# A change to a kernel

A Trainium2 kernel in raw Bass for eight cores. Each change is traced through the code before it is run; then its result is given, and at the end why.

## The reference

~~~python
import jax, jax.numpy as jnp
from jax import lax
import numpy as np
D_MODEL = 1024
BATCH = 4
SEQ = 4096
DEPTH = 4
CHUNK = 64
N_MEM = 256
N_BRANCH = 4
GROUPS = 4
GROUP_W = D_MODEL // 8
MIX_W = GROUPS * GROUP_W
SHORT_K = 3
POOL_WINDOWS = (2, 4, 8, 16)
SGU_BLOCK = 128
CONF_K = 31
D_FF = 2816
XA_HEADS = 4
XA_HEAD_DIM = D_MODEL // XA_HEADS
EPS = 1e-6
IN_COLS = 3 * MIX_W + MIX_W + 2 * MIX_W + 2 * MIX_W
IN_SPLITS = (MIX_W, 2 * MIX_W, 3 * MIX_W, 4 * MIX_W, 6 * MIX_W)
kernel_name = "hybrid_gated_conv_pool_sgu_conformer_block"
def rmsnorm(x, g):
    xf = x.astype(jnp.float32)
    y = xf * lax.rsqrt(jnp.mean(xf * xf, axis=-1, keepdims=True) + EPS)
    return (y * g.astype(jnp.float32)).astype(x.dtype)
def layernorm(x, g, b):
    xf = x.astype(jnp.float32)
    mu = jnp.mean(xf, axis=-1, keepdims=True)
    var = jnp.mean(jnp.square(xf - mu), axis=-1, keepdims=True)
    y = (xf - mu) * lax.rsqrt(var + EPS)
    return (y * g.astype(jnp.float32) + b.astype(jnp.float32)).astype(x.dtype)
def causal_depthwise_conv(x, w, b):
    k, c = w.shape
    y = lax.conv_general_dilated(x, w[:, None, :].astype(x.dtype), window_strides=(1,),
                                 padding=[(k - 1, 0)],
                                 dimension_numbers=('NWC', 'WIO', 'NWC'),
                                 feature_group_count=c)
    return y + b
def swiglu(h, w1, w3, w2):
    return (jax.nn.silu(h @ w1) * (h @ w3)) @ w2
def short_conv_mixer(xa, ba, ca, w, b):
    return ba * causal_depthwise_conv(ca * xa, w, b)
def pool_mixer(p, w_grp, scale):
    bsz, s, _ = p.shape
    pg = p.reshape(bsz, s, GROUPS, GROUP_W)
    pos = jnp.arange(1, s + 1, dtype=jnp.float32)
    outs = []
    for gi, win in enumerate(POOL_WINDOWS):
        xg = pg[:, :, gi].astype(jnp.float32)
        cs = jnp.cumsum(xg, axis=1)
        lag = jnp.pad(cs, ((0, 0), (win, 0), (0, 0)))[:, :s]
        mean = (cs - lag) / jnp.minimum(pos, float(win))[None, :, None]
        outs.append(mean - xg)
    pooled = jnp.stack(outs, axis=2).astype(p.dtype)
    mixed = jnp.einsum('bsgc,gcd->bsgd', pooled, w_grp)
    return mixed.reshape(bsz, s, MIX_W) * scale
def sgu_mixer(gc, ln_g, ln_b, ws, bs):
    bsz, s, _ = gc.shape
    gc = jax.nn.gelu(gc)
    u, v = jnp.split(gc, 2, axis=-1)
    v = layernorm(v, ln_g, ln_b)
    cidx = jnp.arange(SGU_BLOCK) // CHUNK
    mask = cidx[None, :] <= cidx[:, None]
    wm = jnp.where(mask[None], ws, jnp.zeros_like(ws))
    vb = v.reshape(bsz, s // SGU_BLOCK, SGU_BLOCK, GROUPS, GROUP_W)
    mixed = jnp.einsum('gij,bnjgc->bnigc', wm, vb) + bs.T[None, None, :, :, None]
    return u * mixed.reshape(bsz, s, MIX_W)
def conformer_conv_mixer(d, w, b, ln_g, ln_b):
    a, gate = jnp.split(d, 2, axis=-1)
    y = causal_depthwise_conv(a * jax.nn.sigmoid(gate), w, b)
    return jax.nn.silu(layernorm(y, ln_g, ln_b))
def memory_cross_attention(h, mem_n, wq, wk, wv, wo):
    bsz, s, _ = h.shape
    q = (h @ wq).reshape(bsz, s, XA_HEADS, XA_HEAD_DIM)
    k = (mem_n @ wk).reshape(bsz, -1, XA_HEADS, XA_HEAD_DIM)
    v = (mem_n @ wv).reshape(bsz, -1, XA_HEADS, XA_HEAD_DIM)
    scores = jnp.einsum('bshd,bmhd->bhsm', q.astype(jnp.float32), k.astype(jnp.float32))
    probs = jax.nn.softmax(scores * (XA_HEAD_DIM ** -0.5), axis=-1).astype(v.dtype)
    o = jnp.einsum('bhsm,bmhd->bshd', probs, v).reshape(bsz, s, D_MODEL)
    return o @ wo
def setup_inputs(seed: int = 0) -> dict:
    key = jax.random.key(seed)
    ks = iter(jax.random.split(key, 64))
    L, D = DEPTH, D_MODEL
    def w(shape, fan_in):
        return jax.random.normal(next(ks), shape, jnp.float32) * (fan_in ** -0.5)
    def gain(shape):
        return 1.0 + 0.05 * jax.random.normal(next(ks), shape, jnp.float32)
    def bias(shape, s=0.02):
        return s * jax.random.normal(next(ks), shape, jnp.float32)
    return {
        'x': jax.random.normal(next(ks), (BATCH, SEQ, D), jnp.float32),
        'mem': jax.random.normal(next(ks), (BATCH, N_MEM, D), jnp.float32),
        'ffn1_pre_g': gain((L, D)),
        'ffn1_post_g': gain((L, D)),
        'ffn1_w1': w((L, D, D_FF), D),
        'ffn1_w3': w((L, D, D_FF), D),
        'ffn1_w2': w((L, D_FF, D), D_FF),
        'mix_pre_g': gain((L, D)),
        'mix_post_g': gain((L, D)),
        'w_in': w((L, D, IN_COLS), D),
        'conv_a_w': w((L, SHORT_K, MIX_W), SHORT_K),
        'conv_a_b': bias((L, MIX_W)),
        'pool_w': w((L, GROUPS, GROUP_W, GROUP_W), GROUP_W),
        'pool_scale': gain((L, MIX_W)),
        'sgu_ln_g': gain((L, MIX_W)),
        'sgu_ln_b': bias((L, MIX_W)),
        'sgu_ws': w((L, GROUPS, SGU_BLOCK, SGU_BLOCK), SGU_BLOCK),
        'sgu_b': 1.0 + bias((L, GROUPS, SGU_BLOCK), 0.05),
        'conv_d_w': w((L, CONF_K, MIX_W), CONF_K),
        'conv_d_b': bias((L, MIX_W)),
        'conv_d_ln_g': gain((L, MIX_W)),
        'conv_d_ln_b': bias((L, MIX_W)),
        'w_branch': w((L, N_BRANCH, MIX_W, D), MIX_W),
        'w_gate': w((L, D, N_BRANCH * D), D),
        'b_gate': bias((L, N_BRANCH * D)),
        'w_o': w((L, D, D), D),
        'xa_pre_g': gain((L, D)),
        'xa_post_g': gain((L, D)),
        'mem_g': gain((L, D)),
        'xa_wq': w((L, D, D), D),
        'xa_wk': w((L, D, D), D),
        'xa_wv': w((L, D, D), D),
        'xa_wo': w((L, D, D), D),
        'ffn2_pre_g': gain((L, D)),
        'ffn2_post_g': gain((L, D)),
        'ffn2_w1': w((L, D, D_FF), D),
        'ffn2_w3': w((L, D, D_FF), D),
        'ffn2_w2': w((L, D_FF, D), D_FF),
    }
def reference(x, mem, ffn1_pre_g, ffn1_post_g, ffn1_w1, ffn1_w3, ffn1_w2,
              mix_pre_g, mix_post_g, w_in, conv_a_w, conv_a_b, pool_w, pool_scale,
              sgu_ln_g, sgu_ln_b, sgu_ws, sgu_b, conv_d_w, conv_d_b, conv_d_ln_g, conv_d_ln_b,
              w_branch, w_gate, b_gate, w_o,
              xa_pre_g, xa_post_g, mem_g, xa_wq, xa_wk, xa_wv, xa_wo,
              ffn2_pre_g, ffn2_post_g, ffn2_w1, ffn2_w3, ffn2_w2):
    bsz, s, _ = x.shape
    for l in range(DEPTH):
        h = rmsnorm(x, ffn1_pre_g[l])
        x = x + 0.5 * rmsnorm(swiglu(h, ffn1_w1[l], ffn1_w3[l], ffn1_w2[l]), ffn1_post_g[l])
        h = rmsnorm(x, mix_pre_g[l])
        z = h @ w_in[l]
        xa, ba, ca, p, gc, d = jnp.split(z, IN_SPLITS, axis=-1)
        y_a = short_conv_mixer(xa, ba, ca, conv_a_w[l], conv_a_b[l]) @ w_branch[l, 0]
        y_b = pool_mixer(p, pool_w[l], pool_scale[l]) @ w_branch[l, 1]
        y_c = sgu_mixer(gc, sgu_ln_g[l], sgu_ln_b[l], sgu_ws[l], sgu_b[l]) @ w_branch[l, 2]
        y_d = conformer_conv_mixer(d, conv_d_w[l], conv_d_b[l], conv_d_ln_g[l],
                                   conv_d_ln_b[l]) @ w_branch[l, 3]
        gates = jax.nn.sigmoid(h @ w_gate[l] + b_gate[l]).reshape(bsz, s, N_BRANCH, D_MODEL)
        merged = (gates[:, :, 0] * y_a + gates[:, :, 1] * y_b
                  + gates[:, :, 2] * y_c + gates[:, :, 3] * y_d)
        x = x + rmsnorm(merged @ w_o[l], mix_post_g[l])
        h = rmsnorm(x, xa_pre_g[l])
        mem_n = rmsnorm(mem, mem_g[l])
        xa_out = memory_cross_attention(h, mem_n, xa_wq[l], xa_wk[l], xa_wv[l], xa_wo[l])
        x = x + rmsnorm(xa_out, xa_post_g[l])
        h = rmsnorm(x, ffn2_pre_g[l])
        x = x + 0.5 * rmsnorm(swiglu(h, ffn2_w1[l], ffn2_w3[l], ffn2_w2[l]), ffn2_post_g[l])
    return x
~~~

## The kernel

This version passes the check below. Parts that the changes do not touch are left out, as marked.

~~~python
import contextlib
import numpy as np
import concourse.bass as bass
import concourse.mybir as mybir
from concourse.bass_utils import run_bass_kernel_spmd
F32 = mybir.dt.float32
BF16 = mybir.dt.bfloat16
I32 = mybir.dt.int32
AF = mybir.ActivationFunctionType
ALU = mybir.AluOpType
AX = mybir.AxisListType
NCORES = 8
# ... lines 13 to 16 left out
HALO = 256
TOK = OWN + HALO
GM = 768
NG = 3
# ... lines 21 to 26 stand in the diff
EPS = 1e-6
SLOT = 2048
NSLOT = 6
GRAN = 64
def rng(g, first):
    return max(g * GM, first), (g + 1) * GM
# ... lines 33 to 46 left out
def _items():
    it = []
    it += [(('f1_13', j), 2048) for j in range(NH)]
    it += [(('f1_2', c, h), 1408) for c in range(8) for h in range(2)]
    it += [('wsT', 512), ('poolw', 512)]
    it += [(('inD', j), 2048) for j in range(4)]
    it += [(('inCu', j), 2048) for j in range(2)]
    it += [(('inCv', j), 2048) for j in range(2)]
    it += [(('inB', j), 2048) for j in range(2)]
# ... lines 56 to 62 stand in the diff
    it += [(('f2_13', j), 2048) for j in range(NH)]
    it += [(('f2_2', c, h), 1408) for c in range(8) for h in range(2)]
    return it
ITEM_OFF = {}
# ... lines 67 to 71 left out
class Ctx:
# ... lines 73 to 115 left out
    def sbuf(self, name, shape, dt):
        self.space[name] = 's'
        return self.stack.enter_context(self.nc.sbuf_tensor(name, list(shape), dt))
# ... lines 119 to 225 left out
    def mm(self, groups):
        reads = []
        writes = []
        for out, pairs in groups:
            writes.append(out)
            for l, r in pairs:
                reads.append(l)
                reads.append(r)
        deps = self._deps(reads, writes)
        self._emit_waits('pe', deps)
        ins = None
        for out, pairs in groups:
            n = len(pairs)
            for i, (l, r) in enumerate(pairs):
                ins = self.nc.tensor.matmul(out, l, r, start=(i == 0), stop=(i == n - 1))
                self.nins += 1
        self.cnt['pe'] += 1
        us = sum(self.free(r) * 0.000417 + 0.0025 for _, pairs in groups for _, r in pairs)
        self.done['pe', self.cnt['pe']] = self._spend('pe', deps, us)
        ins.then_inc(self.sem['pe'], 1)
        self._record('pe', self.cnt['pe'], reads, writes)
# ... lines 247 to 276 left out
    def wait_all(self, e, sems):
        self._emit_waits(e, {s: self.cnt[s] for s in sems if self.cnt[s] > 0})
class Side:
    def __init__(self, k):
# ... lines 281 to 288 stand in the diff
        was, self.busy = self.busy, True
        try:
            t[1] = next(t[0])
        except StopIteration:
            self.tasks.remove(t)
        self.busy = was
    def _ready(self, t, slack):
        if t[1] is None:
            return True
        eng, aps = t[1]
        k = self.k
# ... lines 300 to 305 stand in the diff
            return
        for t in list(self.tasks):
            while t in self.tasks and not (t[2] is not None and t[2] in self.tasks) and self._ready(t, slack):
                self._piece(t)
    def finish(self, t):
        if t is None:
            return
        if t in self.tasks:
            self.finish(t[2])
        while t in self.tasks:
            self._piece(t)
class Buf:
    def __init__(self, t, words):
        self.t = t
        self.words = words
    def f32(self, off, n):
        assert off % 4 == 0 and off // 4 + n <= self.words, (off, n, self.words)
        return self.t[:, off // 4:off // 4 + n]
    def bf16(self, off, n):
        assert off % 4 == 0 and n % 2 == 0 and off // 4 + n // 2 <= self.words, (off, n, self.words)
        return self.t[:, off // 4:off // 4 + n // 2].bitcast(BF16)
def build_program(nlayers=DEPTH):
# ... lines 328 to 336 left out
    with contextlib.ExitStack() as st:
        k = Ctx(nc, st)
        side = Side(k)
# ... lines 340 to 347 left out
        biasT = k.sbuf("biasT", [128, 512], F32)
        wsT = k.sbuf("wsTs", [128, 512], BF16)
        poolw = k.sbuf("poolws", [128, 512], BF16)
        miscc = k.sbuf("misc_s", [128, 65 + 32], F32)
        identb = k.sbuf("identb", [128, 128], BF16)
        onesD = k.sbuf("onesD", [128, 128], BF16)
        ones512 = k.sbuf("ones512", [128, 128], BF16)
        ones1 = k.sbuf("ones1", [128, 128], BF16)
        frA = k.sbuf("frA", [128, 4, 2], F32)
        frB = k.sbuf("frB", [128, 4, 16], F32)
# ... lines 358 to 366 stand in the diff
        psi = {'n': 0, 'w': 0}
        held = []
        def PS(us=1.2):
            side.tick(0.5 * us)
            while len(held) > 4 and not side.busy:
                b = held[0]
                while b in held:
                    side._piece(holder[b])
            while psi['n'] % 8 in held:
                psi['n'] += 1
            i = psi['n'] % 8
            psi['n'] += 1
            return ps[i]
        bank = {p.name: i for i, p in enumerate(ps)}
        holder = {}
        def hold(*banks):
            held.extend(bank[p.name] for p in banks)
# ... lines 384 to 386 left out
        def release(p):
            held.remove(bank[p.name])
        def col(l, name, idx):
            o = COL[name] + idx
            return colt[l % 2][:, o:o + 1]
        def aps(*xs):
            return [x for x in xs if x is not None and not isinstance(x, (int, float))]
        def act(out, in_, func, bias=None, scale=None):
            kw = {}
            if bias is not None:
                kw['bias'] = bias
            if scale is not None:
                kw['scale'] = scale
            us = 0.19 + 0.00077 * k.free(in_) + (0.09 if aps(bias, scale) else 0.0)
            if func not in (AF.Copy, AF.Identity, AF.Square):
                tab = 'e' if func in (AF.Exp, AF.Ln) else func
                us += 1.28 if tab != k.table else 0.0
                k.table = tab
# ... lines 405 to 416 stand in the diff
        def stt(out, in0, scalar, in1, op0, op1):
            k.op('dve', lambda e: e.scalar_tensor_tensor(out=out, in0=in0, scalar=scalar, in1=in1, op0=op0, op1=op1),
                 aps(in0, scalar, in1), [out], dus(out))
        def vcopy(out, in_):
            k.op('dve', lambda e: e.tensor_copy(out=out, in_=in_), [in_], [out], dus(out))
        def vmemset(ap, val):
            k.op('dve', lambda e: e.memset(ap, val), (), [ap])
        def witem(l, name):
            off, ln = ITEM_OFF[name]
            s = psi['w'] % NSLOT
            psi['w'] += 1
            k.dma('pool', ssem[s], slots[s][:, 0:ln], ws_d[l, :, off:off + ln])
            return slots[s][:, 0:ln]
        def units(ap, nu, kc):
            return ap.rearrange("p (u k n) -> p u k n", u=nu, k=kc, n=128)
# ... lines 432 to 436 left out
        xb = [(g * GM + b0, bn) for g in range(NG) for b0, bn in split(GM)]
        for i, (t0, bn) in enumerate(xb):
            k.dma('sp', k.new_sem(f"xl{i}"), xT[:, :, t0:t0 + bn], x_d[:, :, t0:t0 + bn])
        vmemset(onesD[:, :], 1.0 / D)
        vmemset(ones512[:, :], 1.0 / 512)
        vmemset(ones1[:, :], 1.0)
        hmask = miscc[:, 0:1]
        pinv = miscc[:, 1:65].rearrange("p (g t) -> p g t", g=4)
        id32 = miscc[:, 65:97]
# ... lines 446 to 454 stand in the diff
            for c in range(8):
                yield 'a', [srcs[c]]
                act(q[:, c, 0:n], srcs[c], AF.Square)
            yield 'p', [q[:, c, 0:n] for c in range(8)]
            p = PS()
            k.mm([(p[:, 0:n], [(onesD[:, :], q[:, c, 0:n]) for c in range(8)])])
            act(rs[:, 0:n], p[:, 0:n], AF.Ln, bias=EPS, scale=1.0)
            act(rs[:, 0:n], rs[:, 0:n], AF.Exp, scale=-0.5)
        def pre_stats(lo, hi):
            for i, (b0, bn) in enumerate(split(hi - lo)):
# ... lines 465 to 478 left out
        outT = R1.f32(0, 8 * GM).rearrange("p (c t) -> p c t", c=8)
        def epi_block(l, x0, b0, bn, gname, coef, rs):
            yield from rstd_of([outT[:, c, b0:b0 + bn] for c in range(8)], bn, rs)
            for c in range(8):
                o = outT[:, c, b0:b0 + bn]
                xx = xT[:, c, x0:x0 + bn]
                yield 'd', [rs[:, 0:bn]]
                stt(o, o, col(l, gname, c), rs[:, 0:bn], ALU.mult, ALU.mult)
                stt(xx, o, coef, xx, ALU.mult, ALU.add)
        def epilogue(l, lo, hi, gname, coef):
            for i, (b0, bn) in enumerate(split(hi - lo)):
                yield from epi_block(l, lo + b0, b0, bn, gname, coef, rse[i])
# ... lines 491 to 493 left out
        def ffn_phase(l, pfx, pre, post, first, nxt):
            n = 0
            for g in range(NG):
                lo, hi = rng(g, first)
                BL = split(hi - lo)
                for j in range(NH):
                    wu = units(witem(l, (pfx + '_13', j)), 2, 8)
# ... lines 501 to 510 left out
                h_task = None
                if g < NG - 1:
                    h_task = norm_start(prenorm(l, *rng(g + 1, first), pre))
                elif nxt is not None:
                    h_task = norm_start(prenorm(nxt[0], *rng(0, nxt[1]), nxt[2]))
                for c in range(8):
                    w2 = [witem(l, (pfx + '_2', c, h)).rearrange("p (k n) -> p k n", n=128) for h in range(2)]
                    for b0, bn in BL:
                        p = PS(3.6)
                        k.mm([(p[:, 0:bn], [(w2[j // 11][:, j % 11, :], gT[:, j, b0:b0 + bn]) for j in range(NH)])])
# ... lines 521 to 547 stand in the diff
        def mixer_prelude(l):
            off, ln = ITEM_OFF['wsT']
            k.dma('pool', lsem['lwsT'], wsT[:, :], ws_d[l, :, off:off + ln])
# ... lines 551 to 555 left out
            yield 'd', [colt[l % 2][:, :]]
# ... lines 557 to 576 left out
        def mixer_group(l, g, nxt, prelude):
            lo, hi = rng(g, A_IN[l])
            os_, _ = rng(g, A_OUT[l])
# ... lines 580 to 582 left out
            OB = split(n)
            L = FR + n
            def zmm(unit, p0, pn):
                p = PS()
                k.mm([(p[:, 0:pn], [(unit[:, kc, :], hT[:, kc, p0 - lo:p0 - lo + pn]) for kc in range(8)])])
                return p
# ... lines 589 to 596 left out
            def replicate(j):
                r = rep[j]
                k.dma_batch('sp', rsem[j], [(r[32 * s:32 * s + 32, cg, 0:L - 1 - max(s, 3)],
                                             glu[j][32 * cg:32 * cg + 32, s + 1:L - max(s, 3) + s])
                                            for cg in range(4) for s in range(4)], [r[:, :, :]])
            nsg = 0
            for j in range(4):
                wu = units(witem(l, ('inD', j)), 2, 8)
                for b0, bn in zb:
                    p0 = z0 + b0
                    c0 = p0 - (os_ - FR)
                    p = zmm(wu[:, 1], p0, bn)
                    s = sig[nsg % 2]
                    nsg += 1
                    act(s[:, 0:bn], p[:, 0:bn], AF.Sigmoid)
# ... lines 612 to 618 stand in the diff
                for u in range(2):
                    for b0, bn in OB:
                        p = zmm(wu[:, u], os_ + b0, bn)
# ... lines 622 to 629 stand in the diff
                m = len(ts_)
                o = 32 * (i % 2)
                sm = lambda a, b: small[:, o + a:o + b]
                mv = sm(12, 12 + 2 * m)
# ... lines 634 to 645 stand in the diff
                         [sm(6 * q, 6 * q + 6)], [sm(12 + 2 * q, 14 + 2 * q)])
                yield 'd', [mv]
                ts(v, var, EPS, None, ALU.add)
                rsqrt_small(y, v, w)
# ... lines 650 to 658 stand in the diff
                          for c in range(4)])
                    hold(p2)
                    hold_for(chains[i], p2)
                    yield 'd', [p2[:, :]]
                    for c in range(4):
                        z = slice(c * 128, (c + 1) * 128)
                        stt(vt[:, z], p2[:, z], col(l, 'sgu_ln_g', c), biasT[:, z], ALU.mult, ALU.add)
                    release(p2)
                    a = max(os_, t * 128)
                    n_ = (t + 1) * 128 - a
                    f = 128 - n_
# ... lines 670 to 684 stand in the diff
                for b0, bn in OB:
                    p = PS()
                    k.mm_striped(8, [p[32 * c:32 * c + 32, 0:bn] for c in range(4)],
                                 [[wtap[:, j, c, q, :] for c in range(4)] for q in range(8)],
                                 [[r[:, c, 4 * q + b0:4 * q + b0 + bn] for c in range(4)] for q in range(8)])
                    act(yD[:, j, b0:b0 + bn], p[:, 0:bn], AF.Identity, bias=col(l, 'conv_d_b', j))
# ... lines 691 to 698 stand in the diff
                if q % 2 == 0:
                    wb = units(witem(l, ('inB', q // 2)), 2, 8)
                pb_ = pbuf[q % 2]
                for b0, bn in zb:
                    p0 = z0 + b0
# ... lines 704 to 713 stand in the diff
                sh = 1
                while sh < win:
                    f = FR - (win - 2 * sh)
                    tt(oth[:, f:L], cur[:, f:L], cur[:, f - sh:L - sh], ALU.add)
# ... lines 718 to 720 left out
                stt(po, cur[:, FR:L], 1.0 / win, pb_[:, FR:L], ALU.mult, ALU.subtract)
                if g == 0:
                    c = HALO - (os_ - FR)
                    t16 = small[:, 64:80]
                    tt(t16, cur[:, c:c + 16], pinv[:, q, :], ALU.mult)
                    tt(sB[:, q, c - FR:c - FR + 16], t16, pb_[:, c:c + 16], ALU.subtract)
                def fin(q=q):
                    for b0, bn in OB:
                        yield 'p', [sB[:, q, b0:b0 + bn]]
                        p = PS()
# ... lines 731 to 736 stand in the diff
                cx = cxs[j % 2]
                for b0, bn in zb:
                    p0 = z0 + b0
                    c0 = p0 - (os_ - FR)
                    p = zmm(wu[:, 0], p0, bn)
                    xs = xs_[nx % 2]
                    nx += 1
                    act(xs[:, 0:bn], p[:, 0:bn], AF.Copy)
                    p2 = zmm(wu[:, 1], p0, bn)
                    tt(cx[:, c0:c0 + bn], p2[:, 0:bn], xs[:, 0:bn], ALU.mult)
                fringe(cx, 2, frA[:, j, :])
                wu = units(witem(l, ('inAb', j)), 1, 8)
                for bi, (b0, bn) in enumerate(OB):
                    acc = accs[bi]
                    c0 = FR + b0
                    p = zmm(wu[:, 0], os_ + b0, bn)
                    act(acc[:, 0:bn], cx[:, c0:c0 + bn], AF.Identity,
                        scale=col(l, 'conv_a_w', 8 + j), bias=col(l, 'conv_a_b', j))
                    for tap in (1, 0):
                        s0 = c0 - 2 + tap
# ... lines 757 to 838 stand in the diff
        memt = RW.f32(0, 8 * NMEM).rearrange("p (c m) -> p c m", c=8)
        memn = R0.bf16(24576, 8 * NMEM).rearrange("p (c m) -> p c m", c=8)
        msq = R0.bf16(28672, 8 * NMEM).rearrange("p (c m) -> p c m", c=8)
        kT = RM.bf16(0, 8 * NMEM).rearrange("p (c m) -> p c m", c=8)
        vT = RM.bf16(4096, 8 * NMEM).rearrange("p (c m) -> p c m", c=8)
        Am = R0.bf16(0, 8192).rearrange("p (c m) -> p c m", c=8)
        Bm = R0.bf16(16384, 8192).rearrange("p (c d) -> p c d", c=8)
        pT = [RM.bf16(6144 * i, 8 * 384).rearrange("p (c t) -> p c t", c=8) for i in range(2)]
        ptile = [RW.bf16(2048 * i, 1024) for i in range(4)]
        def mem_norm(l):
            k.dma('sp', lsem['lmem'], RW.f32(0, 8 * NMEM), mem_d[:, :])
            yield 'd', [RW.f32(0, 8 * NMEM)]
            if l == 0:
                yield from rstd_of([memt[:, c, :] for c in range(8)], NMEM, mrs[:, :], msq)
            for c in range(8):
                yield 'd', [mrs[:, :]]
                stt(memn[:, c, :], memt[:, c, :], col(l, 'mem_g', c), mrs[:, :], ALU.mult, ALU.mult)
        def evict(i, out, in_):
            if i % 2:
                vcopy(out, in_)
# ... lines 859 to 864 stand in the diff
                    wu = units(witem(l, (nm, h)), 2, 8)
                    p = PS()
                    k.mm([(p[:, u * NMEM:(u + 1) * NMEM], [(wu[:, u, kc, :], memn[:, kc, :]) for kc in range(8)])
# ... lines 868 to 870 left out
            for h in range(4):
                wu = witem(l, ('wqT', h)).rearrange("p (e d) -> p e d", e=2)
                for dc in range(0, 8, 2):
                    p = PS()
# ... lines 875 to 879 left out
            for h in range(4):
                wu = witem(l, ('xo', h)).rearrange("p (e d) -> p e d", e=2)
# ... lines 882 to 888 left out
            def soft(i, p0, p1, tn, dst):
                o = 16 * i
                sm = lambda a, b: small[0:tn, o + a:o + b]
# ... lines 892 to 899 left out
                for h in range(4):
# ... lines 901 to 903 left out
                    act(pt[0:tn, h * 256:(h + 1) * 256], p[0:tn, (h % 2) * 256:(h % 2) * 256 + 256], AF.Exp,
                        bias=sm(4 + h, 5 + h), scale=1.0 / 16.0)
# ... lines 906 to 921 left out
                pp = PS()[:, :].bitcast(BF16).rearrange("p (c t) -> p c t", c=8)
# ... lines 923 to 927 left out
            def scores(n, b):
                g, b0, bn = b
                mine = []
                for t0 in range(0, bn, 128):
                    tn = min(128, bn - t0)
                    i = len(tiles) % 4
                    if len(tiles) >= 4:
                        side.finish(tiles[-4])
                    pp = []
                    for u in range(2):
                        p = PS()
                        k.mm([(p[0:tn, :], [(hT[:, kc, b0 + t0:b0 + t0 + tn], Am[:, kc, u * 512:(u + 1) * 512])
# ... lines 940 to 946 stand in the diff
                return mine
            def product(n, b, mine):
                g, b0, bn = b
                for t in mine:
                    side.finish(t)
                if n >= 2:
                    side.finish(eps[n - 2])
                o0 = (n % 2) * 384
                for c in range(8):
                    p = PS()
# ... lines 957 to 960 left out
            for g in range(NG):
                lo, hi = rng(g, A_OUT[l])
# ... lines 963 to 966 left out
            for n, b in enumerate(blocks):
                g = b[0]
                if n % 2 == 0:
                    side.finish(h_task)
                    h_task = None
# ... lines 972 to 978 left out
                if n % 2:
                    side.finish(st_task)
                    if g < NG - 1:
                        h_task = side.start(pre_apply(l, *rng(g + 1, A_OUT[l]), 'xa_pre'))
                    elif nxt is not None:
                        h_task = side.start(pre_apply(nxt[0], *rng(0, nxt[1]), nxt[2]))
                if before is not None:
                    product(*before)
# ... lines 987 to 992 stand in the diff
        PRE = {'ffn1': 'ffn1_pre', 'mix': 'mix_pre', 'xa': 'xa_pre', 'ffn2': 'ffn2_pre'}
        side.finish(norm_start(prenorm(0, *rng(0, A_IN[0]), 'ffn1_pre')))
        for i, (ph, l, first) in enumerate(phases):
# ... lines 996 to 999 left out
            if ph == 'ffn1':
                ffn_phase(l, 'f1', 'ffn1_pre', 'ffn1_post', first, nxt)
                prelude = side.start(mixer_prelude(l))
# ... lines 1003 to 1010 left out
        for t0, bn in xb:
# ... lines 1012 to 1019 left out
def _unit(W, s, kc):
    return W[:, s * 128:(s + 1) * 128].reshape(kc, 128, 128).transpose(1, 0, 2).reshape(128, kc * 128)
def _wide(W, kc):
    return W.reshape(kc, 128, W.shape[1]).transpose(1, 0, 2).reshape(128, kc * W.shape[1])
def _pack_layer(inp, l):
    f = lambda n: np.asarray(inp[n][l], dtype=np.float32)
    out = np.empty((128, WLEN), np.float32)
    def put(name, arr):
        off, ln = ITEM_OFF[name]
        assert arr.shape == (128, ln), (name, arr.shape, ln)
        out[:, off:off + ln] = arr
    cat = lambda *a: np.concatenate(a, 1)
# ... lines 1032 to 1041 left out
    for j in range(4):
        put(('inAxc', j), cat(cu(j * 128), cu(1024 + j * 128)))
        put(('inAb', j), cu(512 + j * 128))
        put(('inD', j), cat(cu(3072 + j * 128), cu(3584 + j * 128)))
    for j in range(2):
        put(('inB', j), cat(cu(1536 + 2 * j * 128), cu(1536 + (2 * j + 1) * 128)))
        put(('inCu', j), cat(cu(2048 + 2 * j * 128), cu(2048 + (2 * j + 1) * 128)))
        put(('inCv', j), _wide(win[j * 512:(j + 1) * 512, 2560:3072], 4))
    put('poolw', f('pool_w').transpose(1, 0, 2).reshape(128, 512))
    put('wsT', f('sgu_ws').transpose(2, 0, 1).reshape(128, 512))
# ... lines 1052 to 1059 stand in the diff
            put((nm, h), cat(_unit(W, 2 * h, 8), _unit(W, 2 * h + 1, 8)))
    wqT, xo = f('xa_wq').T, f('xa_wo')
    for h in range(4):
        put(('wqT', h), _wide(wqT[h * 256:(h + 1) * 256], 2))
        put(('xo', h), _wide(xo[h * 256:(h + 1) * 256], 2))
    return out
def _pack_cols(inp):
# ... lines 1067 to 1070 left out
    for l in range(DEPTH):
        b = l * NCOL
        def put(name, arr):
            cols[:, b + COL[name]:b + COL[name] + arr.shape[1]] = arr
# ... lines 1075 to 1128 left out
~~~

## The check

Each version is built for the chip and then run in the instruction-level simulator with its race detector on. The run must end, and the outputs must be finite and agree with the reference within bounds. A version can fail by a data race, a semaphore race, a deadlock, NaN or inf, wrong values, a read of memory that it has not written, or a refusal by the build. The simulator fills memory that was never written with NaN and refuses most reads of bytes that still belong to an earlier tile.

## Change 1, to the kernel above

~~~diff
--- before.py
+++ after.py
@@ -21,6 +21,9 @@
 A_IN = [0, 96, 128, 224]
 A_OUT = [96, 128, 224, 256]
 FR = 32
+PAIRS = ((2, 0), (1, 3))
+LAG = 4
+BEHIND = (8.0, 8.0, 4.0, 2.0)
 NMEM = 256
 DFF = 2816
 NH = DFF // 128
@@ -56,7 +59,8 @@
     for j in range(4):
         it += [(('inAxc', j), 2048), (('inAb', j), 1024)]
     for c in range(8):
-        it += [(('gate', c, h), 2048) for h in range(2)] + [(('branch', c), 2048)]
+        for h in range(2):
+            it += [(('gate', c, h), 2048), (('branch', c, h), 1024)]
     it += [(('wo', h), 2048) for h in range(4)]
     for n in ('wk', 'wv', 'wqT', 'xo'):
         it += [((n, h), 2048) for h in range(4)]
@@ -281,8 +285,8 @@
         self.k = k
         self.tasks = []
         self.busy = False
-    def start(self, gen, after=None):
-        t = [gen, None, after]
+    def start(self, gen, after=None, behind=0.0):
+        t = [gen, None, after, behind]
         self.tasks.append(t)
         return t
     def _piece(self, t):
@@ -300,6 +304,7 @@
         now = k.t['pe']
         if k.at(aps) > now + (0.0 if 'p' in eng else slack):
             return False
+        slack += t[3]
         return not (('a' in eng and k.t['act'] > now + slack) or ('d' in eng and k.t['dve'] > now + slack))
     def tick(self, slack=0.6):
         if self.busy:
@@ -358,9 +363,9 @@
         frD = k.sbuf("frD", [128, 4, FR], BF16)
         mrs = k.sbuf("mrs", [128, NMEM], F32)
         small = k.sbuf("small", [128, 96], F32)
-        R0 = Buf(k.sbuf("R0", [128, 34624 // 4], F32), 34624 // 4)
-        RM = Buf(k.sbuf("RM", [128, 12288 // 4], F32), 12288 // 4)
-        R1 = Buf(k.sbuf("R1", [128, 25024 // 4], F32), 25024 // 4)
+        R0 = Buf(k.sbuf("R0", [128, 34688 // 4], F32), 34688 // 4)
+        RM = Buf(k.sbuf("RM", [128, 12544 // 4], F32), 12544 // 4)
+        R1 = Buf(k.sbuf("R1", [128, 24576 // 4], F32), 24576 // 4)
         RN = Buf(k.sbuf("RN", [128, 12288 // 4], F32), 12288 // 4)
         RW = Buf(k.sbuf("RW", [128, 8192 // 4], F32), 8192 // 4)
         ps = [k.psum(f"ps{i}", [128, 512], F32) for i in range(8)]
@@ -405,12 +410,14 @@
             k.op('act', lambda e: e.activation(out=out, in_=in_, func=func, **kw), aps(in_, bias, scale), [out], us)
         def dus(ap):
             return 0.15 + 0.00106 * k.free(ap)
+        def bf(*aps):
+            return all(x.dtype == BF16 for x in aps)
         def tt(out, in0, in1, op):
             k.op('dve', lambda e: e.tensor_tensor(out=out, in0=in0, in1=in1, op=op), [in0, in1], [out], dus(out))
         def ts(out, in0, s1, s2, op0, op1=None):
             if s2 is None:
                 k.op('dve', lambda e: e.tensor_scalar(out=out, in0=in0, scalar1=s1, scalar2=None, op0=op0),
-                     aps(in0, s1), [out], dus(out))
+                     aps(in0, s1), [out], dus(out) * (0.55 if bf(out, in0) else 1.0))
             else:
                 k.op('dve', lambda e: e.tensor_scalar(out=out, in0=in0, scalar1=s1, scalar2=s2, op0=op0, op1=op1),
                      aps(in0, s1, s2), [out], dus(out))
@@ -446,9 +453,9 @@
         sq = RN.bf16(0, 8 * 384).rearrange("p (c t) -> p c t", c=8)
         rsb = [RN.f32(6144, 384), RN.f32(7680, 384)]
         rse = [RN.f32(9216, 384), RN.f32(10752, 384)]
-        norm = {'t': None}
+        norm = {'t': None, 'behind': 0.0}
         def norm_start(gen):
-            norm['t'] = side.start(gen, norm['t'])
+            norm['t'] = side.start(gen, norm['t'], norm['behind'])
             return norm['t']
         def rstd_of(srcs, n, rs, sq_=None):
             q = sq if sq_ is None else sq_
@@ -521,27 +528,28 @@
                         act(outT[:, c, b0:b0 + bn], p[:, 0:bn], AF.Copy)
                 side.finish(h_task)
                 norm_start(epilogue(l, lo, hi, post, 0.5))
-        sbr = [R0.bf16(o, 4 * GM).rearrange("p (c t) -> p c t", c=4) for o in (0, 6144, 12736, 18880)]
+        sbr = [R0.bf16(o, 4 * GM).rearrange("p (c t) -> p c t", c=4) for o in (0, 6400, 12800, 18944)]
         sA, sB, sC, sD = sbr
         ZL = FR + GM
-        glu = [R0.bf16(25024 + 1600 * i, ZL) for i in range(4)]
-        sig = [R0.f32(31424 + 1600 * i, 400) for i in range(2)]
+        glu = [R0.bf16(25088 + 1600 * i, ZL) for i in range(4)]
+        sig = [R0.f32(31488 + 1600 * i, 400) for i in range(2)]
         merged = RM.bf16(0, 8 * GM).rearrange("p (c t) -> p c t", c=8)
         yD = RM.f32(0, 4 * GM).rearrange("p (c t) -> p c t", c=4)
         rep = [b.bf16(o, 4 * (ZL - 4)).rearrange("p (c t) -> p c t", c=4)
-               for b, o in ((R0, 0), (R0, 6368), (R1, 0), (R1, 6368))]
+               for b, o in ((R0, 0), (R0, 6400), (RM, 6144), (R0, 0))]
         pbuf = [R1.f32(3200 * i, ZL) for i in range(2)]
         pta, ptb = R1.f32(6400, ZL), R1.f32(9600, ZL)
         xs_ = [R1.f32(1600 * i, 400) for i in range(2)]
         cxs = [R1.f32(3200 + 3200 * i, ZL) for i in range(2)]
         accs = [R1.f32(9600 + 1536 * i, 384) for i in range(2)]
-        vts = [R1.f32(12736 + 2048 * i, 512) for i in range(4)]
-        vns = [R1.bf16(20928 + 1024 * i, 512) for i in range(4)]
-        ybf = [R1.bf16(12800 + 768 * i, 384) for i in range(4)]
-        ysq = [R1.bf16(15872 + 768 * i, 384) for i in range(4)]
-        mean_sb, var_sb = R1.f32(18944, 384), R1.f32(20480, 384)
+        vts = [R1.f32(12800 + 2048 * i, 512) for i in range(5)]
+        vns = [R0.bf16(31488 + 1024 * i, 512) for i in range(3)]
+        ybf = [R0.bf16(25088 + 768 * i, 384) for i in range(4)]
+        ysq = [R0.bf16(28160 + 768 * i, 384) for i in range(4)]
+        mean_sb, var_sb = R0.f32(31232, 384), R0.f32(32768, 384)
         gsb = [R1.f32(1536 * i, 384) for i in range(3)]
-        macc, prod = R1.f32(4608, 384), R1.f32(6144, 384)
+        prod = R1.f32(4608, 384)
+        maccs = [[R1.f32(6144 + 1536 * (2 * i + b), 384) for b in range(2)] for i in range(LAG + 1)]
         wtap = RW.bf16(0, 4096).rearrange("p (j g q c) -> p j g q c", j=4, g=4, q=8)
         wsu = wsT[:, :].rearrange("p (g i) -> p g i", g=4)
         pwu = poolw[:, :].rearrange("p (g d) -> p g d", g=4)
@@ -612,7 +620,7 @@
                     p2 = zmm(wu[:, 0], p0, bn)
                     tt(glu[j][:, c0:c0 + bn], p2[:, 0:bn], s[:, 0:bn], ALU.mult)
                 fringe(glu[j], FR, frD[:, j, :])
-                if j < 2:
+                if j < 3:
                     replicate(j)
             for jj in range(2):
                 wu = units(witem(l, ('inCu', jj)), 2, 8)
@@ -622,8 +630,6 @@
                         act(sC[:, 2 * jj + u, b0:b0 + bn], p[:, 0:bn], AF.Gelu_apprx_tanh)
             side.finish(norm['t'])
             side.finish(prelude)
-            replicate(2)
-            replicate(3)
             wv = [witem(l, ('inCv', h)).rearrange("p (k n) -> p k n", k=4) for h in range(2)]
             chains = {}
             def gate_pair(ts_, i, banks):
@@ -634,12 +640,12 @@
                 mean, var = (mv.rearrange("p (t q) -> p t q", q=2)[:, :, q] for q in range(2))
                 v, y, w, nb = sm(16, 16 + m), sm(18, 18 + m), sm(20, 20 + m), sm(22, 22 + m)
                 for q in range(m):
-                    vt = vts[2 * (i % 2) + q]
+                    vt = vts[(2 * i + q) % 5]
                     yield 'a', [banks[q][:, :]]
                     act(vt, banks[q][:, :], AF.Gelu_apprx_tanh)
                     release(banks[q])
                 for q in range(m):
-                    vt = vts[2 * (i % 2) + q]
+                    vt = vts[(2 * i + q) % 5]
                     yield 'd', [vt]
                     k.op('dve', lambda e: e.bn_stats(out=sm(6 * q, 6 * q + 6), in_=vt), [vt], [sm(6 * q, 6 * q + 6)], 0.69)
                     k.op('dve', lambda e: e.bn_aggr(out=sm(12 + 2 * q, 14 + 2 * q), in_=sm(6 * q, 6 * q + 6)),
@@ -650,9 +656,11 @@
                 stt(nb, mean, -1.0, y, ALU.mult, ALU.mult)
                 for q in range(m):
                     yield 'a', [nb]
-                    act(vns[2 * (i % 2) + q], vts[2 * (i % 2) + q], AF.Identity, bias=sm(22 + q, 23 + q), scale=sm(18 + q, 19 + q))
+                    if q and i:
+                        side.finish(chains[i - 1])
+                    act(vns[(2 * i + q) % 3], vts[(2 * i + q) % 5], AF.Identity, bias=sm(22 + q, 23 + q), scale=sm(18 + q, 19 + q))
                 for q in range(m):
-                    t, vt, vn = ts_[q], vts[2 * (i % 2) + q], vns[2 * (i % 2) + q]
+                    t, vt, vn = ts_[q], vts[(2 * i + q) % 5], vns[(2 * i + q) % 3]
                     yield 'p', [vn]
                     p2 = PS()
                     k.mm([(p2[:, c * 128:(c + 1) * 128], [(vn[:, c * 128:(c + 1) * 128], wsu[:, c, :])])
@@ -670,15 +678,16 @@
                     dst = sC[:, :, a - os_:a - os_ + n_]
                     tt(dst, vt.rearrange("p (g i) -> p g i", g=4)[:, :, f:128], dst, ALU.mult)
             def v_pair(ts_, i):
-                side.finish(chains.get(i - 2))
                 banks = []
                 for t in ts_:
                     p = PS()
+                    if banks:
+                        side.finish(chains.get(i - 2))
                     c0 = t * 128 - lo
                     k.mm([(p[:, :], [(hT[:, kc, c0:c0 + 128], wv[kc // 4][:, kc % 4, :]) for kc in range(8)])])
                     hold(p)
                     banks.append(p)
-                chains[i] = side.start(gate_pair(ts_, i, banks))
+                chains[i] = side.start(gate_pair(ts_, i, banks), behind=BEHIND[0])
                 hold_for(chains[i], *banks)
             def conv(j):
                 r = rep[j]
@@ -691,8 +700,9 @@
             tiles = list(range(os_ // 128, hi // 128))
             for i in range(0, len(tiles), 2):
                 v_pair(tiles[i:i + 2], i // 2)
-            for j in range(4):
-                conv(j)
+            conv(0)
+            replicate(3)
+            conv(1)
             wb = None
             ch_b = []
             for q in range(4):
@@ -704,10 +714,6 @@
                     c0 = p0 - (os_ - FR)
                     p = zmm(wb[:, q % 2], p0, bn)
                     act(pb_[:, c0:c0 + bn], p[:, 0:bn], AF.Copy)
-                if q == 0:
-                    for t in chains.values():
-                        side.finish(t)
-                    lnd = side.start(d_norm(l, OB, n))
                 fringe(pb_, 16, frB[:, q, :])
                 win = 2 << q
                 cur, oth = pb_, pta
@@ -731,6 +737,13 @@
                         k.mm([(p[:, 0:bn], [(pwu[:, q, :], sB[:, q, b0:b0 + bn])])])
                         act(sB[:, q, b0:b0 + bn], p[:, 0:bn], AF.Copy, scale=col(l, 'pool_scale', q))
                 ch_b.append(side.start(fin()))
+            conv(2)
+            conv(3)
+            for t in chains.values():
+                side.finish(t)
+            lnd = []
+            for b0, bn in OB:
+                lnd.append(side.start(d_norm(l, b0, bn), lnd[-1] if lnd else None, BEHIND[2]))
             nx = 0
             for j in range(4):
                 wu = units(witem(l, ('inAxc', j)), 2, 8)
@@ -757,82 +770,87 @@
                         stt(acc[:, 0:bn], cx[:, s0:s0 + bn], col(l, 'conv_a_w', 4 * tap + j), acc[:, 0:bn],
                             ALU.mult, ALU.add)
                     tt(sA[:, j, b0:b0 + bn], p[:, 0:bn], acc[:, 0:bn], ALU.mult)
-            for t in ch_b:
-                side.finish(t)
-            ng = 0
-            for c in range(8):
-                gw = [units(witem(l, ('gate', c, h)), 2, 8) for h in range(2)]
-                bw = units(witem(l, ('branch', c)), 4, 4)
-                if c == 4:
+            ng = [0]
+            def merge(c, h):
+                gw = units(witem(l, ('gate', c, h)), 2, 8)
+                bw = units(witem(l, ('branch', c, h)), 2, 4)
+                for bi, (b0, bn) in enumerate(OB):
+                    m = maccs[c % (LAG + 1)][bi][:, 0:bn]
+                    for i, b in enumerate(PAIRS[h]):
+                        p = zmm(gw[:, i], os_ + b0, bn)
+                        s = gsb[ng[0] % 3]
+                        ng[0] += 1
+                        act(s[:, 0:bn], p[:, 0:bn], AF.Sigmoid, bias=col(l, 'b_gate', b * 8 + c))
+                        if b == 1:
+                            for t in ch_b:
+                                side.finish(t)
+                        if b == 3:
+                            side.finish(lnd[bi])
+                        p2 = PS()
+                        k.mm([(p2[:, 0:bn], [(bw[:, i, kc, :], sbr[b][:, kc, b0:b0 + bn]) for kc in range(4)])])
+                        if h == 0 and i == 0:
+                            tt(m, p2[:, 0:bn], s[:, 0:bn], ALU.mult)
+                        else:
+                            tt(prod[:, 0:bn], p2[:, 0:bn], s[:, 0:bn], ALU.mult)
+                            tt(merged[:, c, b0:b0 + bn] if h and i else m, m, prod[:, 0:bn], ALU.add)
+            for step in range(8 + LAG):
+                if step == 5:
                     if g < NG - 1:
                         st_task = norm_start(pre_stats(*rng(g + 1, A_IN[l])))
                     else:
                         st_task = norm_start(pre_stats(*rng(0, nxt[1])))
-                for b0, bn in OB:
-                    for i, b in enumerate((2, 1, 0, 3)):
-                        p = zmm(gw[b // 2][:, b % 2], os_ + b0, bn)
-                        s = gsb[ng % 3]
-                        ng += 1
-                        act(s[:, 0:bn], p[:, 0:bn], AF.Sigmoid, bias=col(l, 'b_gate', b * 8 + c))
-                        if b == 3:
-                            side.finish(lnd)
-                        p2 = PS()
-                        k.mm([(p2[:, 0:bn], [(bw[:, b, kc, :], sbr[b][:, kc, b0:b0 + bn]) for kc in range(4)])])
-                        if i == 0:
-                            tt(macc[:, 0:bn], p2[:, 0:bn], s[:, 0:bn], ALU.mult)
-                        else:
-                            tt(prod[:, 0:bn], p2[:, 0:bn], s[:, 0:bn], ALU.mult)
-                            o = macc[:, 0:bn] if i < 3 else merged[:, c, b0:b0 + bn]
-                            tt(o, macc[:, 0:bn], prod[:, 0:bn], ALU.add)
+                if step < 8:
+                    merge(step, 0)
+                if step >= LAG:
+                    merge(step - LAG, 1)
             side.finish(st_task)
             if g < NG - 1:
                 h_task = side.start(pre_apply(l, *rng(g + 1, A_IN[l]), 'mix_pre'))
             else:
                 h_task = side.start(pre_apply(nxt[0], *rng(0, nxt[1]), nxt[2]))
                 mem_task = side.start(mem_norm(l))
-            for h in range(4):
-                wu = units(witem(l, ('wo', h)), 2, 8)
-                for u in range(2):
-                    for b0, bn in OB:
-                        p = PS()
-                        k.mm([(p[:, 0:bn], [(wu[:, u, kc, :], merged[:, kc, b0:b0 + bn]) for kc in range(8)])])
-                        act(outT[:, 2 * h + u, b0:b0 + bn], p[:, 0:bn], AF.Copy)
-            side.finish(h_task)
+            wus = [units(witem(l, ('wo', h)), 2, 8) for h in range(4)]
+            for bi, (b0, bn) in enumerate(OB):
+                for c in range(8):
+                    p = PS()
+                    k.mm([(p[:, 0:bn], [(wus[c // 2][:, c % 2, kc, :], merged[:, kc, b0:b0 + bn]) for kc in range(8)])])
+                    act(outT[:, c, b0:b0 + bn], p[:, 0:bn], AF.Copy)
+                if bi == 0:
+                    side.finish(h_task)
+                norm_start(epi_block(l, os_ + b0, b0, bn, 'mix_post', 1.0, rse[bi]))
             if g == NG - 1:
                 side.finish(mem_task)
-            norm_start(epilogue(l, os_, hi, 'mix_post', 1.0))
-        def d_norm(l, OB, n):
-            for b0, bn in OB:
-                for j in range(4):
-                    y = yD[:, j, b0:b0 + bn]
-                    yield 'ad', [y]
-                    vcopy(ybf[j][:, 0:bn], y)
-                    act(ysq[j][:, 0:bn], y, AF.Square)
-                yield 'p', [x[j][:, 0:bn] for x in (ybf, ysq) for j in range(4)]
-                pm = PS()
-                k.mm([(pm[:, 0:bn], [(ones512[:, :], ybf[j][:, 0:bn]) for j in range(4)])])
-                pq = PS()
-                k.mm([(pq[:, 0:bn], [(ones512[:, :], ysq[j][:, 0:bn]) for j in range(4)])])
-                mean, var = mean_sb[:, 0:bn], var_sb[:, 0:bn]
-                act(mean, pm[:, 0:bn], AF.Copy)
-                tt(var, mean, mean, ALU.mult)
-                tt(var, pq[:, 0:bn], var, ALU.subtract)
-                ts(var, var, 0.0, None, ALU.max)
-                yield 'a', [var]
-                act(var, var, AF.Ln, bias=EPS, scale=1.0)
-                act(var, var, AF.Exp, scale=-0.5)
-                for j in range(4):
-                    y = yD[:, j, b0:b0 + bn]
-                    yield 'd', [mean]
-                    tt(y, y, mean, ALU.subtract)
-                for j in range(4):
-                    y = yD[:, j, b0:b0 + bn]
-                    yield 'd', [var]
-                    tt(y, y, var, ALU.mult)
-                for j in range(4):
-                    y = yD[:, j, b0:b0 + bn]
-                    yield 'a', [y]
-                    act(sD[:, j, b0:b0 + bn], y, AF.Silu, scale=col(l, 'conv_d_ln_g', j), bias=col(l, 'conv_d_ln_b', j))
+        def d_norm(l, b0, bn):
+            for j in range(4):
+                y = yD[:, j, b0:b0 + bn]
+                yield 'ad', [y]
+                vcopy(ybf[j][:, 0:bn], y)
+                act(ysq[j][:, 0:bn], y, AF.Square)
+            yield 'p', [x[j][:, 0:bn] for x in (ybf, ysq) for j in range(4)]
+            pm = PS()
+            k.mm([(pm[:, 0:bn], [(ones512[:, :], ybf[j][:, 0:bn]) for j in range(4)])])
+            pq = PS()
+            k.mm([(pq[:, 0:bn], [(ones512[:, :], ysq[j][:, 0:bn]) for j in range(4)])])
+            mean, var = mean_sb[:, 0:bn], var_sb[:, 0:bn]
+            act(mean, pm[:, 0:bn], AF.Copy)
+            tt(var, mean, mean, ALU.mult)
+            tt(var, pq[:, 0:bn], var, ALU.subtract)
+            ts(var, var, 0.0, None, ALU.max)
+            yield 'a', [var]
+            act(var, var, AF.Ln, bias=EPS, scale=1.0)
+            act(var, var, AF.Exp, scale=-0.5)
+            for j in range(4):
+                y = yD[:, j, b0:b0 + bn]
+                yield 'd', [mean]
+                tt(y, y, mean, ALU.subtract)
+            for j in range(4):
+                y = yD[:, j, b0:b0 + bn]
+                yield 'd', [var]
+                tt(y, y, var, ALU.mult)
+            for j in range(4):
+                y = yD[:, j, b0:b0 + bn]
+                yield 'a', [y]
+                act(sD[:, j, b0:b0 + bn], y, AF.Silu, scale=col(l, 'conv_d_ln_g', j), bias=col(l, 'conv_d_ln_b', j))
         def mixer_phase(l, nxt, prelude):
             for g in range(NG):
                 mixer_group(l, g, nxt, prelude)
@@ -859,6 +877,7 @@
             else:
                 act(out, in_, AF.Copy)
         def xattn_phase(l, nxt):
+            norm['behind'] = BEHIND[3]
             ne = 0
             for nm, dst in (('wk', kT), ('wv', vT)):
                 for h in range(4):
@@ -940,7 +959,7 @@
                                             for kc in range(8)])])
                         hold(p)
                         pp.append(p)
-                    t = side.start(soft(i, pp[0], pp[1], tn, pT[n % 2][:, :, t0:t0 + tn]))
+                    t = side.start(soft(i, pp[0], pp[1], tn, pT[n % 2][:, :, t0:t0 + tn]), behind=BEHIND[1])
                     hold_for(t, *pp)
                     tiles.append(t)
                     mine.append(t)
@@ -987,6 +1006,7 @@
                 before = (n, b, mine)
             product(*before)
             side.finish(h_task)
+            norm['behind'] = 0.0
         phases = []
         for l in range(nlayers):
             phases += [('ffn1', l, A_IN[l]), ('mix', l, A_IN[l]), ('xa', l, A_OUT[l]), ('ffn2', l, A_OUT[l])]
@@ -1052,8 +1072,8 @@
     wg, wb = f('w_gate'), f('w_branch')
     for c in range(8):
         for h in range(2):
-            put(('gate', c, h), cat(_unit(wg, 2 * h * 8 + c, 8), _unit(wg, (2 * h + 1) * 8 + c, 8)))
-        put(('branch', c), cat(*[_unit(wb[b], c, 4) for b in range(4)]))
+            put(('gate', c, h), cat(*[_unit(wg, b * 8 + c, 8) for b in PAIRS[h]]))
+            put(('branch', c, h), cat(*[_unit(wb[b], c, 4) for b in PAIRS[h]]))
     for nm, src in (('wo', 'w_o'), ('wk', 'xa_wk'), ('wv', 'xa_wv')):
         W = f(src)
         for h in range(4):
~~~

### Trace

1. Hunks, in order.
 - Constants `PAIRS`, `LAG`, `BEHIND`.
 - Branch weights split into `('branch', c, h)` of 1024.
 - `Side.start` and `_ready` gain `behind`.
 - R0 34688, RM 12544, R1 24576 bytes.
 - `bf` changes a cost estimate only.
 - `norm_start` passes `behind`.
 - Layout: `sbr`, `glu`, `sig`, `rep`, `vts`, `vns`, `ybf`, `ysq`, mean/var and `maccs` move.
 - `replicate` runs for j<3 early, and j=3 after `conv(0)`.
 - `gate_pair` uses modulo 5 and modulo 3 slots, and `v_pair` moves its `side.finish(chains.get(i - 2))` behind `if banks:`.
 - Convs are spread around the pool stage.
 - `d_norm` becomes one task per block.
 - The merge runs in lagged halves.
 - The `wo` loop is block-outer, with `epi_block` per block.
 - `xattn_phase` sets `behind`; host packing follows `PAIRS`.

2. Sizes. GM=768 and FR=32, so ZL=800.
 - R0: sA 0–6144, sB 6400–12544, sC 12800–18944, sD 18944–25088, glu 25088–31488, sig 31488–34688. This fills R0 exactly.
 - RM: merged and yD take 12288. rep[2] is 4*796*2=6368 bytes from 6144, ending at 12512, within 12544.
 - R1: outT 24576 exactly; vts 12800+5*2048=23040; maccs 6144+10*1536=21504.
 - The three buffers change by +64, +256 and -448, so SBUF shrinks by 128 bytes. No assert of `Buf` fires.

3. Weights. Does the branch split match the packing? `merge` takes `units(..., 2, 8)` of 2048 and `units(..., 2, 4)` of 1024. The host packs `for b in PAIRS[h]` in both, and the bias index is `b * 8 + c`. Item order does not matter to the stream, since `witem` looks up `ITEM_OFF`. Shapes and names agree. In `wo`, four items are held in six slots, and no printed side task calls `witem`.

4. rep[0], rep[1] and rep[3]. rep[3] shares R0 0–6368 with rep[0]. `replicate(3)` is issued after `conv(0)`, the last reader of rep[0], and glu[3] (29888–31488) must survive until then. During the v stage `vns` lies at 31488–34560, over `sig` only, so glu[3] stays. ybf, ysq and mean (25088–32768) overlay glu, but `d_norm` is started after `conv(3)`. rep[1] at 6400–12768 is read by `conv(1)`, before the pool stage writes sB. sA is written after `conv(3)`. These are sound in issue order. `k.mm` and `k.op` pass their operands as reads and writes for waits, although the bodies of `_deps` and `mm_striped` are left out.

5. rep[2]. It now lies in RM from 6144, and so does half of yD. Who overwrites it before its last read? `yD = RM.f32(0, 4 * GM)` gives yD[j] bytes 3072j to 3072j+3072: yD[0] 0–3072, yD[1] 3072–6144, yD[2] 6144–9216, yD[3] 9216–12288. `conv(0)` and `conv(1)` end at 6144 and leave rep[2] whole. The pool stage touches R1 and sB only.

6. `conv(2)` by hand, for a full group (n=768) taken as two blocks of 384, the width that `accs`, `mean_sb` and `gsb` are sized for.
 - Block 0 (b0=0): `k.mm_striped` reads `r[:, c, 4*q + b0:4*q + b0 + bn]`. Then `act(yD[:, j, b0:b0 + bn], p[:, 0:bn], AF.Identity, ...)` with j=2 writes 384 fp32 at RM 6144–7680.
 - Row c=0 of rep[2] occupies 6144 to 6144+1592=7736.
 - Block 1 (b0=384): for c=0 and q=0 the read is elements 384–768, bytes 6912–7680. For q=7 it is elements 412–796, bytes 6968–7736.
 - The intersection with the write is 6912–7680 for q=0 and 6968–7680 for q=7.
 
 So nearly the whole c=0 operand of block 1 is fp32 output of block 0, read as bf16. Nothing between the blocks refills rep[2]. The waits that the tracker would emit order the read after the write in issue order, and that makes the read deterministic and wrong, not a race.

7. Is there an escape through block order or block size? With the block at 384 first, yD[2] bytes 7680–9216 would cover most of row 1 (7736–9328), part of which the other block needs. For a shorter first group (n=672, two blocks of 336) the write is 6144–7488 and the read begins at 6816. `split` is left out, but 384-wide scratch forces at least two blocks at n=768. The overlap holds each way.

8. What values result? Each fp32 word supplies two bf16 values. The high half is an ordinary number. The low half consists of the low mantissa bits of a PSUM sum plus bias, which are close to arbitrary. About one in 256 arbitrary patterns has an exponent of all ones, that is Inf or NaN, and many others are near 1e30. Block 1 reads about 192 low halves on each of 128 partitions, about 24,500 words, so roughly 96 are Inf or NaN. The matmul contracts over partitions and multiplies each by a tap, so columns of `yD[0:32, 2, 384:768]` become NaN or inf. Even a zero tap gives NaN.

9. Does it stay inside? `d_norm` sends the values through `ones512`, so the mean of those tokens is NaN or inf across all channels. `ts(var, var, 0.0, None, ALU.max)` may hide a NaN in var, but `tt(y, y, mean, ALU.subtract)` carries it on. Silu, the branch product, `merged`, `w_o` and the residual follow. Groups 1 and 2 are owned tokens, so it reaches the output.

10. `conv(3)` reads rep[3] in R0 and writes yD[3], so it has no such overlap.

11. Merge. Can `merged` overwrite yD before block 1's norm? merged[c] sits at 1536c. At step 4, `merge(0, 1)` with bi=0 writes bytes 0–768 after `side.finish(lnd[0])`. That is yD[0] block 0, already consumed; block 1 of yD[0] starts at 1536. The bi=1 write follows `side.finish(lnd[1])`, and later c come after both. maccs: five slots for a lag of four. At step 5 slot 0 is rewritten by c=5, after c=0's second half at step 4. This closes.

12. `v_pair`. `if banks:` guards `side.finish(chains.get(i - 2))`, so a lone last tile skips it. With five tiles (layer 1, group 0: os_=128, tiles 1–5), chain 2 shares `small` at o=0 with chain 0, and vns[1] too. If chain 0 were still pending, its scalars could be overwritten. This depends on the modelled clocks in `_ready`, so it is only possible. It would give finite wrong values later than the fault of step 6.

13. The epilogue for bi=0 uses rse[0] and bi=1 uses rse[1], and `norm_start` chains them over the shared `sq`. outT in R1 is written after the last maccs read. The next group finishes `norm['t']` before `vts` is used.

14. Weighing. The certain fault is `conv(2)` overwriting its own rep[2] input after the first block, on every schedule, from the first mixer group on. It is ordered, in bounds and on written memory, so no race, build refusal or unwritten read is expected. Reinterpreted low halves make non-finite values almost sure, ahead of a merely wrong finite result. The forecast is NaN or inf in the conformer branch and the output.

Verdict before the run: it produces NaN or inf (chance of passing: 3 in 100).

### Result

The version produced NaN or inf.

~~~text
NonfiniteError: RM has 72 nan elements, 0.17578125%
~~~

## Trying a fix

Step 6 found it. The shape fits a bf16 `rep[2]` operand in `RM`: 72 at 0.17578125% makes 40960 elements, 128 partitions by 320 columns, likely block 1 of n=672. This repair takes 6368 bytes outside `yD` and `sB` until `conv(2)`; idle `sD` plus the start of spent `glu[0]` supplies them.

~~~diff
--- before.py
+++ after.py
@@ -537,5 +537,5 @@
         yD = RM.f32(0, 4 * GM).rearrange("p (c t) -> p c t", c=4)
         rep = [b.bf16(o, 4 * (ZL - 4)).rearrange("p (c t) -> p c t", c=4)
-               for b, o in ((R0, 0), (R0, 6400), (RM, 6144), (R0, 0))]
+               for b, o in ((R0, 0), (R0, 6400), (R0, 18944), (R0, 0))]
         pbuf = [R1.f32(3200 * i, ZL) for i in range(2)]
         pta, ptb = R1.f32(6400, ZL), R1.f32(9600, ZL)
~~~

`rep[2]` now spans R0 18944 to 25312, away from `yD`, `sB`, `sC`, `vns` and `glu[3]`. It enters `glu[0]` by 224 bytes, after `replicate(0)` was issued; the tracker likely makes the later DMA wait for that read. `ybf` and `sD` are written only after `conv(2)`. No buffer grows. The left-out `dma_batch` and the lone tile of step 12, with its skipped wait, remain the risks. A pass is likely. Chance of passing: 87 in 100.

The patched version passed the check.

The run confirms that moving `rep[2]` to R0 18944 is enough; the patched version was not run on a chip. It cures the fault: no yD store meets the replica. It costs a shared 224 bytes with `glu[0]`, whose wait rests on the left-out `_deps` and `dma_batch`, as the try says. The split of n=672 is a guess. A larger RM would also serve, if SBUF has the space.

## Why change 1 failed

The rule comes from the code: where a loop's output shares bytes with its input, each byte of that input must be read by every block that needs it before any block stores over that byte, and the waits keep issue order, wrong or right. The kernel before the change kept `rep` in R0 and R1, apart from yD in RM. A chip would be harmed, since the program order itself feeds it the wrong bytes.

The trace in hindsight. Steps 5 to 8 decided it; step 6's byte ranges recount correctly. The message fits step 8's estimate of how many low halves become NaN: for 384-wide blocks the step estimated 96 Inf or NaN, and a 320-wide view gives about 80 against the 72 NaN reported.

Step 5 is false in "The pool stage touches R1 and sB only": in group 0 it also writes `t16 = small[:, 64:80]`, and `fringe(pb_, 16, frB[:, q, :])` takes frB. RM stays untouched, so its conclusion stands.

Step 4 leaned on the left-out `_deps`, step 7 on the left-out `split`. Its two blocks of 336 for n=672 do not fit the 320-wide view, if that view comes from the first group of layer 0. A division into 352 and 320 would fit, and it overlaps in the same way. Step 12's possible second fault, the lone tile skipping `side.finish(chains.get(i - 2))`, stands unchanged in the patched version; its pass shows no harm in that run, and no run isolates it.

To carry over. When a change moves an operand into the buffer that holds the same loop's output, compute both byte ranges per block, with element sizes, and check that no block's store lands on input which a later block still reads.
